# A change to a kernel

A Trainium2 kernel in raw Bass. Each change is traced through the code before it is run; then its result is given, and at the end why.

## The inputs

From the reference program:

~~~python
D_MODEL = 2048
BATCH = 1
SEQ = 256
DEPTH = 1
GRID_W = 64
N_META = 16
EPS = 1e-6
NEG_INF = -1e30
NA_HEADS = 8
NA_HEAD_DIM = 128
NA_WIN_ROWS = 8
NA_WIN_COLS = 16
NA_COL_BLOCK = 16
NA_KEY_COLS = NA_COL_BLOCK + NA_WIN_COLS
MLA_HEADS = 8
MLA_Q_RANK = 512
MLA_KV_RANK = 256
MLA_NOPE_DIM = 128
MLA_ROPE_DIM = 64
MLA_V_DIM = 128
MLA_QK_DIM = MLA_NOPE_DIM + MLA_ROPE_DIM
ROPE_THETA = 10000.0
Q_BLOCK = 128
D_FF = 5632
CONV_W = 3
NA_WIDTH = NA_HEADS * NA_HEAD_DIM
MLA_WIDTH = MLA_HEADS * MLA_V_DIM
D_MIX = NA_WIDTH + MLA_WIDTH
IN_COLS = 3 * NA_WIDTH + MLA_Q_RANK + MLA_KV_RANK + MLA_ROPE_DIM
IN_SPLITS = [NA_WIDTH, 2 * NA_WIDTH, 3 * NA_WIDTH, 3 * NA_WIDTH + MLA_Q_RANK, 3 * NA_WIDTH + MLA_Q_RANK + MLA_KV_RANK]
HEAD_DIM = 128
MOBA_HEADS = 8
MOBA_BLOCK = 256
MOBA_TOPK = 3
MOBA_Q_CHUNK = 32
SB_HEADS = 8
SB_Q_BLOCK = 128
POOL_WINDOWS = (2, 4, 8, 16)
POOL_GROUPS = len(POOL_WINDOWS)
POOL_GROUP = 256
POOL_WIDTH = POOL_GROUP * POOL_GROUPS
N_BRANCH = 3
def setup_inputs(seed=0):
    out = dict(first_inputs(seed))
    for name, value in second_inputs(seed + 1).items():
        if name != "x":
            out[name + "_2"] = value
    return out
def setup_inputs(seed=0):
    import zlib
    import numpy as np
    out = dict(_drawn_inputs(seed))
    spreads = {}
    factors = {'conv_b': 8.0,
     'norm_mix_2': 6.208,
     'norm_ffn_2': 17.829,
     'pool_scale_2': 8.0,
     'norm_final_2': 7.919,
     'rel_bias_2': 4.884}
    for name, (base, spread) in spreads.items():
        noise = np.random.default_rng([zlib.crc32(name.encode()), seed]).standard_normal(out[name].shape)
        drawn = base * np.exp(spread * noise) if base else spread * noise
        out[name] = __import__('jax').numpy.asarray(drawn.astype(out[name].dtype))
    for name, factor in factors.items():
        out[name] = (out[name] * factor).astype(out[name].dtype)
    return out
~~~

## The kernel

This version passes the check below. Parts that the changes do not touch are left out, as marked.

~~~python
from contextlib import ExitStack
import numpy as np
import concourse.bass as bass
from concourse import mybir
F32 = mybir.dt.float32
F32R = mybir.dt.float32r
ACT = mybir.ActivationFunctionType
ALU = mybir.AluOpType
AX_X = mybir.AxisListType.X
P = 128
D = 2048
DB = D // P
META = 16
SEQ = 256
L = META + SEQ
Q0 = META - 2
NQ = L - Q0
# ... lines 18 to 23 left out
HEADS = 8
EPS = 1e-6
NEG = -1e30
FF = 5632
FFB = FF // P
# ... lines 29 to 33 left out
ROPE = 64
# ... lines 35 to 40 left out
GC = 512
# ... lines 42 to 45 left out
CD = DB // 2
CF = FFB // 2
CH = HEADS // 2
CC = DB // 4
VEC_SIZES = dict(mix_g=DB, ffn_g=DB, conv_w=3 * FFB, conv_b=FFB, cq_g=CQB, ckv_g=CKVB, na_q_g=1,
                 na_k_g=1, q_nope_g=1, q_rope_g=1, k_nope_g=1, k_rope_g=1, out_g=DB, mix2_g=DB,
                 ffn2_g=DB, final_g=DB, pool_scale=HEADS)
VEC = {name: sum(list(VEC_SIZES.values())[:i]) for i, name in enumerate(VEC_SIZES)}
NVEC = sum(VEC_SIZES.values())
# ... lines 55 to 57 left out
    def past(self, chunks, groups):
        return At(self.n + chunks, self.g + groups)
class Turn:
    def __init__(self, at, i, chunks, groups):
        assert chunks % RING == 0
        self.first, self.i, self.chunks, self.groups = at, i, chunks, groups
def chunks_behind(at, j=0):
    return at.n + j if isinstance(at, At) else at.i * at.chunks + (at.first.n + j)
def groups_behind(at, per, j=0):
    return at.g * per + j if isinstance(at, At) else at.i * (at.groups * per) + (at.first.g * per + j)
def shifted(at, chunks, groups):
    if isinstance(at, At):
        return at.past(chunks, groups)
    return Turn(at.first.past(chunks, groups), at.i, at.chunks, at.groups)
# ... lines 72 to 77 left out
def build(nc, hT, wts, vecs, ident, ones, tril, triu, cos_sin, na_bias, relT, onehot,
# ... lines 79 to 82 left out
    with ExitStack() as ctx:
        def sb(name, shape, dt=F32):
            return ctx.enter_context(nc.sbuf_tensor(name, shape, dt))
        def sem(name):
            return ctx.enter_context(nc.semaphore(name))
# ... lines 88 to 93 stand in the diff
        vec = sb("vec", [P, NVEC])
        ident_s = sb("ident_s", [P, P])
# ... lines 96 to 102 left out
        quad_a, quad_b = quads[:, 0], quads[:, 1]
# ... lines 104 to 108 left out
        def at(name, offset, shape, dt=F32):
            return nc.alloc_sbuf_tensor_at(name, shape, dt, offset=arena + offset)
# ... lines 111 to 126 left out
        T0 = 73984
# ... lines 128 to 152 left out
        dist = quad_a[0:HEADS].rearrange("p e n -> p (e n)")[:, 0:DISTS + 1]
        onehot_s = at("onehot_s", T0 + 2048, [BUCKETS, DISTS + 1])
        neg_s = at("neg_s", T0 + 4096, [HEADS, DISTS + 1])
# ... lines 156 to 166 stand in the diff
        pool_b = at("pool_b", 14 * 1024, [P, 2, SEQ])
        SBN = 3 * P
        sbz = at("sbz", 16384, [P, SBN])
        sbl = at("sbl", 17920, [P, SBN])
        sbs = at("sbs", 19456, [P, SBN])
        sbsl = at("sbsl", 19456, [P, SBN], F32R)
        sbkv = at("sbkv", 22016, [P, 2, SEQ])
# ... lines 174 to 186 stand in the diff
        cos_s, sin_s, kpe, kpe_sq = (tab[:, k, :] for k in range(4))
        kpe_g = quad_b[0:ROPE, 3, :]
# ... lines 189 to 206 left out
        act_hi, act_ready = sem("act_hi"), sem("act_ready")
# ... lines 208 to 215 left out
        m_sum, m_hi, m_ready = sem("m_sum"), sem("m_hi"), sem("m_ready")
        hg_ready, out_ready, stored = sem("hg_ready"), sem("out_ready"), sem("stored")
        STEPS = ("sqn", "sq", "sqa", "vc", "sums", "rs", "qk", "vtp", "vt", "scores", "sx", "exp", "p", "pt", "ptc", "ptd", "pv", "out", "done")
        S = {k: {s: sem(f"{k}_{s}") for s in STEPS} for k in ("na", "mla", "moba")}
        SB = {s: sem(f"sb_{s}") for s in ("copy", "z", "zs", "ln", "sp", "sh", "sl", "cum", "u", "exp", "a", "pv", "out", "done")}
# ... lines 221 to 238 left out
        MLA = Att("mla", QR, QT, L, KR, float(MLA_QK) ** -0.5, sx, pt, vt, osq, small, ss)
        MOBA = Att("moba", P, SEQ // P, SEQ, P, float(P) ** -0.5, sx, pt,
# ... lines 241 to 248 left out
        AT_OUTA = AT_OUTB.past(4 * CH, 4)
        AT_FFN = AT_OUTA.past(4 * CH, 4)
        AT_DOWN = AT_FFN.past(11 * 2 * CD, 22)
        AT_IN2 = AT_DOWN.past(4 * CF, 4)
# ... lines 253 to 258 left out
        AT_FFN2 = AT_OUT2.past(4 * CD, 4)
# ... lines 260 to 285 left out
        def flat(ap):
            return ap.rearrange("p e n -> p (e n)")
        def in_turn(ap):
            return ap.rearrange("p (s a) -> p a s", s=2)
        def halves(ap):
            return ap.rearrange("p (s a) -> p s a", s=2)
        def bank(ob, n, rows=slice(0, P), first=0):
# ... lines 293 to 298 stand in the diff
            return acc[:, ob, 0:2 * SEQ].rearrange("p (k a s) -> p s a k", k=2, s=2)
        def weights_in_turn(ap):
            return ap.rearrange("p (s a) -> p a s", s=2)
        def token_bank(t):
# ... lines 303 to 308 stand in the diff
            return raw[:, slot, :].rearrange("p (k c) -> p k c", c=ROPE)
        block = ctx.enter_context(nc.Block())
        @block.sync
        def _(sp):
# ... lines 313 to 315 left out
            sp.dma_start(vec[:], vecs).then_inc(vec_landed, 16)
# ... lines 317 to 351 left out
        def _(pool):
# ... lines 353 to 390 left out
            for g, w in enumerate(WINDOWS):
                u = qkvu[:, 6 * HEADS + 2 * g:6 * HEADS + 2 * g + 2, :]
                src, step = u, 1
                while step < w:
                    dst = pool_b[:] if step in (2, 8) else pool_a[:]
                    then(pool.tensor_copy(dst[:, :, 0:step], src[:, :, 0:step]))
                    then(pool.tensor_tensor(dst[:, :, step:SEQ], src[:, :, step:SEQ], src[:, :, 0:SEQ - step], ALU.add))
                    src, step = dst, 2 * step
# ... lines 399 to 407 left out
        def _(act):
            def high_part(at, j):
# ... lines 410 to 413 left out
                if is_rope_keys(at, j):
                    act.activation(kpe_w[:, :, 0:ROPE], rope_keys(slot_of(at, j)), ACT.Copy).then_inc(hi_ready, 1)
                    return
                act.activation(whi[:, slot_of(at, j), :], raw[:, slot_of(at, j), :], ACT.Copy).then_inc(hi_ready, 1)
# ... lines 418 to 420 left out
            def inv_rms(dst, src, n_features, wait, wait_n, done):
# ... lines 422 to 424 left out
                act.activation(dst, dst, ACT.Exp, scale=-0.5).then_inc(done, 1)
            def residual(at, b0, gain, cols, dst_cols, chunks, evicted):
                high_parts(at, chunks, 2)
                high_parts(shifted(at, chunks, 1), 2)
# ... lines 429 to 436 stand in the diff
            def exponentials(a, hd):
                act.wait_ge(a.s["sx"], hd + 1)
                src, scale = (aux, a.scale) if a is MLA else (a.sx, 1.0)
# ... lines 440 to 445 left out
            def copy_transposed(a, hd):
                act.wait_ge(a.s["pt"], hd + 1)
                r = a.kt[0][2]
                if a is not MOBA:
                    act.activation(a.pt[0:r, 0:2, 0:a.nq], aux[0:r, 0:2, 0:a.nq], ACT.Copy).then_inc(a.s["ptc"], 1)
# ... lines 451 to 458 left out
            def outputs(a, hd, dst, gain):
                act.wait_ge(a.s["pv"], hd + 1)
                scale = vec[:, bass.ds(hd + gain, 1)]
# ... lines 462 to 471 left out
            def mla_rope_squares(hd):
                act.activation(sqr[:], flat(qrope[:, bass.ds(hd, 1), :]), ACT.Square)
                act.activation(qg[:], flat(qrope[:, bass.ds(hd, 1), :]), ACT.Copy,
                               scale=vec[0:ROPE, VEC["q_rope_g"]:VEC["q_rope_g"] + 1]).then_inc(MLA.s["sq"], 1)
# ... lines 476 to 511 left out
            def latent(at, k0, blocks, gain, c0):
                act.wait_ge(bank_free, groups_behind(at, 4, 4 + 4))
                for k in range(blocks):
                    act.activation(lath[:, k0 + k, c0:L], quad_a[:, k, c0:L], ACT.Copy,
                                   scale=vec[:, gain + k:gain + k + 1])
# ... lines 517 to 599 left out
            act.activation(by_column(rs_a[:, 2:NQ]), in_columns(osq_na[:, 2:NQ]), ACT.Exp, scale=-0.5).then_inc(rs_ready, 1)
# ... lines 601 to 603 left out
            def norm_in_first_group(at, k, done=0):
                high_parts(at, CD - 1, done)
                inv_rms(rstd[:], aux[:, 3, 0:L], D, ss_sum, k, rs_ready)
                high_part(at, CD - 1)
            def ffn(start, turn0, k, before_silu, done, wide):
                def turn(at, i, first):
                    norm_in_first_group(at, k, first) if first else high_parts(at, CD, 2)
                    high_parts(shifted(at, CD, 1), before_silu)
                    act.wait_ge(silu_in, i + (turn0 + 1))
                    act.activation(quad_b[:, :, 0:SEQ], quad_b[:, :, 0:SEQ], ACT.Silu).then_inc(silu_out, 1)
# ... lines 614 to 620 stand in the diff
            ffn(AT_FFN, 0, 4, 3, 2, lambda i: i + (WIDE_FFN + 1))
            with act.Fori(0, 2) as i:
                for k in range(2):
                    residual(shifted(Turn(AT_DOWN, i, 2 * CF, 2), k * CF, k), i * 8 + 4 * k, "mix2_g", slice(META, L),
# ... lines 625 to 629 left out
            def values_by_token(at, dst):
                act.wait_ge(block_done, groups_behind(at, 3, 1))
                for t in range(2):
                    if t == 1:
                        act.wait_ge(chunk_used, chunks_behind(at, CD))
                    act.activation(dst[:, :, t * P:(t + 1) * P].rearrange("p (s e) d -> p s e d", e=2), token_values(t),
                                   ACT.Copy, scale=roots[:, t:t + 1]).then_inc(bank_free, 2)
# ... lines 637 to 642 left out
            def moba_head(at, i, by_token):
                act.activation(mq[:], qkvu[:, 0:3 * HEADS, :].rearrange("p (s e) n -> p s e n", e=HEADS)
                               [:, :, bass.ds(i, 1), :].rearrange("p s e n -> p s (e n)"), ACT.Copy)\
                    .then_inc(MOBA.s["qk"], 1)
                for j in range(CD):
                    high_part(at, j)
                    if j == 1:
                        exponentials(MOBA, i)
                    elif j == 3:
# ... lines 652 to 658 stand in the diff
                with act.Fori(first, last) as i:
                    moba_head(Turn(AT_IN2S, i, CD, 1), i, by_token)
            def gate(evicted, count):
                act.wait_ge(evicted, count)
                act.activation(quad_a[:, :, 0:SEQ], quad_a[:, :, 0:SEQ], ACT.Sigmoid).then_inc(gate_out, 1)
            act.wait_ge(MOBA.s["done"], HEADS + 1)
            act.wait_ge(tables_landed, 48)
            act.activation(ones_r[:], ones_s[:], ACT.Copy)
            act.activation(tril_r[:], tril_s[:], ACT.Copy).then_inc(tri_ready, 1)
            with act.Fori(0, 4) as i:
                at = Turn(AT_MERGEA, i, CD + CH, 2)
                for j in range(CD + CH):
                    hd, step = i * 2 + j // 6, j % 6
                    if step == 0:
                        act.activation(sbkv[:], qkvu[:, 4 * HEADS:6 * HEADS, :].rearrange("p (s e) n -> p s e n", e=HEADS)
                                       [:, :, bass.ds(hd, 1), :].rearrange("p s e n -> p s (e n)"), ACT.Copy)\
                            .then_inc(SB["copy"], 1)
                    high_part(at, j)
                    if step == 0:
                        act.wait_ge(SB["zs"], hd + 1)
# ... lines 679 to 682 left out
                        act.activation(sbl[:], sbl[:], ACT.Ln, bias=1.0).then_inc(SB["ln"], 1)
                    elif j in (3, CD + 2):
                        act.wait_ge(SB["u"], hd + 1)
# ... lines 686 to 692 stand in the diff
                        act.wait_ge(SB["sp"], hd + 1)
                        act.activation(sbsh[:], sbs[:], ACT.Copy).then_inc(SB["sh"], 1)
                    if j == CD:
                        act.preload_act_table_set(LN_EXP)
            def merge(start, wide):
                with act.Fori(0, 4) as i:
                    at = Turn(start, i, CD + CH, 2)
                    high_parts(at, CD, 2)
                    high_parts(shifted(at, CD, 1), 2)
                    gate(group_out, i * 2 + (wide + 1))
                    high_parts(shifted(at, CD, 1), CH, 2)
# ... lines 704 to 710 stand in the diff
                high_part(AT_MERGEB, g)
# ... lines 712 to 718 stand in the diff
                residual(Turn(AT_OUT2, i, CD, 1), i * 4, "ffn2_g", slice(META, L), slice(0, SEQ), CD,
                         i + (WIDE_OUT2 + 1))
# ... lines 721 to 723 left out
            def times_final_g(b):
                act.activation(h[:, b, META:L], h[:, b, META:L], ACT.Copy,
                               scale=vec[:, VEC["final_g"] + b:VEC["final_g"] + b + 1]).then_inc(hg_ready, 1)
# ... lines 727 to 742 left out
        def _(dve):
# ... lines 744 to 760 left out
            def times_rms(at, chunks, dst, cols, scale=None):
                scale = rstd if scale is None else scale
# ... lines 763 to 786 left out
            def residual(at, b0, chunks, gain, cols, dst_cols, xh0, sq0, scale=None):
                low_parts(at, chunks - AHEAD if sq0 is None else chunks, 2)
                if sq0 is None:
                    for ob in range(4):
                        wait_block(at, chunks, ob)
                        hb = halves(h[:, b0 + ob, cols])
                        dve.tensor_tensor(hb, bank(ob, SEQ), hb, ALU.add)
                        dve.drain()
                        dve.tensor_tensor(hb, bank(ob, SEQ, first=SEQ), hb, ALU.add).then_inc(bank_free, 1)
# ... lines 796 to 798 left out
                if scale is not None:
                    for ob in range(4):
                        wait_block(at, chunks, ob)
# ... lines 802 to 808 left out
                dve.tensor_tensor(hq, hq, quad_a[:, :, 0:n], ALU.add).then_inc(group_out, 1)
                low_part(following, 1)
                for ob in range(4):
# ... lines 812 to 821 stand in the diff
                R, T, K = a.rows, a.tiles, a.keys
# ... lines 823 to 851 left out
            def outputs(a, hd, hi, lo, gain):
                dve.wait_ge(a.s["out"], hd + 1)
                scale = vec[:, bass.ds(hd + gain, 1)]
# ... lines 855 to 862 left out
                dve.tensor_tensor(a.ss[:, Q0:L], a.ss[:, Q0:L], a.osq[:], ALU.add).then_inc(a.s["done"], 1)
# ... lines 864 to 911 left out
                dve.sem_inc(a.s["done"], 1)
# ... lines 913 to 994 left out
            for j in range(6 * CD):
                hd, step = j // 6, j % 6
                na = hd - 4
                def evict_group():
                    if j % CD == CD - 1:
                        half, part = divmod(j // CD, 3)
                        c0 = 0 if part else Q0
# ... lines 1002 to 1086 left out
            def ffn(start, turn0, k, conv, done):
                c0 = Q0 if conv else META
                nt = L - c0
                def turn(at, i, done=2):
                    low_parts(at, CD, done)
                    if conv:
                        dve.wait_ge(rs_ready, k)
                        times_rms(at, CD, lambda ob: quad_a[:, ob, 0:nt], slice(c0, L))
                    else:
                        sums_times_rms(at, CD, quad_b[:, :, 0:SEQ], (shifted(at, CD, 1), 0), k)
                    dve.drain()
                    if conv:
                        for tap in range(3):
                            low_part(shifted(at, CD, 1), tap)
                            if tap:
                                dve.drain()
                            for ob in range(4):
                                w = vec[:, bass.ds(i * 4 + (VEC["conv_w"] + tap * FFB + ob), 1)]
                                src = quad_a[:, ob, 1 + tap:1 + tap + SEQ]
                                if tap == 0:
                                    last = dve.tensor_scalar(quad_b[:, ob, 0:SEQ], src, w,
                                                             vec[:, bass.ds(i * 4 + (VEC["conv_b"] + ob), 1)],
                                                             ALU.mult, ALU.add)
                                else:
                                    last = dve.scalar_tensor_tensor(quad_b[:, ob, 0:SEQ], src, w, quad_b[:, ob, 0:SEQ],
                                                                    ALU.mult, ALU.add)
                        last.then_inc(silu_in, 1)
                    else:
                        dve.sem_inc(silu_in, 1)
                    at = shifted(at, CD, 1)
                    low_parts(at, CD - 2, 3 if conv else 1)
                    dve.wait_ge(silu_out, i + (turn0 + 1))
                    dve.tensor_tensor(quad_b[:, :, 0:SEQ], quad_b[:, :, 0:SEQ],
                                      rstd[:, META:L].unsqueeze(1).to_broadcast([P, 4, SEQ]), ALU.mult)
                    low_parts(at, CD, CD - 2)
                    product, following = quad_a[:, :, 0:SEQ], shifted(at, CD, 1)
                    sum_parts(at, CD, product, (following, 0))
# ... lines 1124 to 1131 stand in the diff
                dve.memset(ss[:], 0.0)
            ffn(AT_FFN, 0, 4, True, 2)
# ... lines 1134 to 1146 left out
            def moba_head(at, i, by_token):
                for j in range(CD):
                    low_part(at, j)
                    if j == 0:
                        scaled_scores(MOBA, i, bias2, (bias_landed, i * MOBA_LOADS + (16 * NA_DMAS * HEADS + MOBA_LOADS)))
                    elif j == 2:
# ... lines 1153 to 1160 stand in the diff
            for first, last, by_token in MOBA_TURNS:
                with dve.Fori(first, last) as i:
                    moba_head(Turn(AT_IN2S, i, CD, 1), i, by_token)
            def gates(at):
                sums_times_rms(at, CD, quad_a[:, :, 0:SEQ])
            def branch(at, gate_n, dst, ahead):
                sum_parts(at, CH, dst, ahead)
                dve.wait_ge(gate_out, gate_n)
                dve.tensor_tensor(dst, dst, quad_a[:, :, 0:SEQ], ALU.mult).then_inc(group_out, 1)
            def first_branch(at, i):
                dve.wait_ge(gate_out, i + 1)
                for ob in range(4):
                    wait_block(at, CH, ob)
                    dve.tensor_tensor(halves(flat(msum[:, bass.ds(i * 4 + ob, 1), :])), bank(ob, SEQ),
                                      halves(quad_a[:, ob, 0:SEQ]), ALU.mult).then_inc(bank_free, 1)
            def masked_exponentials(hd):
                dve.wait_ge(SB["exp"], hd + 1)
# ... lines 1178 to 1181 left out
            with dve.Fori(0, 4) as i:
                start = Turn(AT_MERGEA, i, CD + CH, 2)
                for j in range(CD + CH):
# ... lines 1185 to 1191 left out
                    if step == 0:
                        dve.wait_ge(SB["z"], hd + 1)
                        dve.tensor_scalar(sbz[:], aux[:, 0, 0:SBN], float(P) ** -0.5, None, ALU.mult).then_inc(SB["zs"], 1)
                    elif step == 1:
                        dve.wait_ge(SB["ln"], hd + 1)
# ... lines 1197 to 1200 left out
                        last.then_inc(SB["sp"], 1)
                        dve.scalar_tensor_tensor(sbz[:], sbz[:], 0.0, sbl[:], ALU.min, ALU.subtract)
                        dve.drain()
                    if j in (1, CD):
                        dve.wait_ge(SB["sh"], hd + 1)
                        dve.tensor_tensor(sbsl[:], sbs[:], sbsh[:].bitcast(F32), ALU.subtract).then_inc(SB["sl"], 1)
                    elif j in (3, CD + 2):
                        dve.wait_ge(SB["cum"], hd + 1)
                        dve.tensor_tensor(sbz[:], sbz[:], aux[:, 2, 0:SBN], ALU.subtract).then_inc(SB["u"], 1)
                    elif j == 4:
# ... lines 1211 to 1218 stand in the diff
                    low_parts(at, CD, 2)
                    gates(at)
                    at = shifted(at, CD, 1)
# ... lines 1222 to 1224 left out
                    mq4 = msum[:, bass.ds(i * 4, 4), :]
                    last = dve.tensor_tensor(mq4, mq4, quad_b[:, :, 0:SEQ], ALU.add)
                    if start is AT_MERGEB:
                        last.then_inc(m_sum, 1)
# ... lines 1229 to 1235 stand in the diff
            for g in range(2):
                low_part(AT_MERGEB, g)
# ... lines 1238 to 1245 stand in the diff
                residual(Turn(AT_OUT2, i, CD, 1), i * 4, CD, "ffn2_g", slice(META, L), slice(0, SEQ),
                         lambda b: i * 4 + (3 * DB + b), i + 13)
            ffn(AT_FFN2, 11, 6, False, 2)
# ... lines 1249 to 1257 left out
        def _(pe):
            def wide_chunk(at, j, chunks, x, x_hi, halfway=None):
                slot = slot_of(at, j)
                pe.wait_ge(lo_ready, chunks_behind(at, j + 1))
                for ob in range(4):
                    if halfway and ob == 2:
                        halfway()
                    if j == 0:
                        pe.wait_ge(bank_free, groups_behind(at, 4, ob + 1))
                    for t in range(2):
                        c = t * GC + ob * P
                        kt = 2 * j + t
                        def low():
                            return pe.matmul(acc[:, ob, 0:SEQ], wlo[:, slot, c:c + P], x_hi(kt), start=False, stop=False)
                        def high(first, final):
                            return pe.matmul(acc[:, ob, 0:2 * SEQ], whi[:, slot, c:c + P], x(kt), start=first, stop=final)
                        if kt < 2 * chunks - 1:
                            high(kt == 0, False)
                            last = low()
                        else:
                            low()
                            last = high(False, True)
# ... lines 1280 to 1299 stand in the diff
            def chunk(at, j, chunks, x_hi, x_lo, n, blocks=4, width=P, row=GC, per_chunk=2, halfway=None):
                slot = slot_of(at, j)
                pe.wait_ge(lo_ready, chunks_behind(at, j + 1))
                for ob in range(blocks):
                    if halfway and ob == 2:
                        halfway()
                    if j == 0:
                        pe.wait_ge(bank_free, groups_behind(at, 4, ob + 1))
                    dst = acc[:, ob, 0:n]
                    for t in range(per_chunk):
                        c = t * row + ob * width
                        hi, lo = whi[:, slot, c:c + width], wlo[:, slot, c:c + width]
                        kt = j * per_chunk + t
                        pe.matmul(dst, hi, x_hi(kt), start=kt == 0, stop=False)
                        pe.matmul(dst, hi, x_lo(kt), start=False, stop=False)
                        last = pe.matmul(dst, lo, x_hi(kt), start=False, stop=kt == chunks * per_chunk - 1)
                    if j == chunks - 1 and ob < blocks - 1:
                        last.then_inc(block_done, 1 if ob < blocks - 2 else 5 - blocks)
                last.then_inc(chunk_used, 1)
            def group(at, chunks, *args, waits={}, **kwargs):
                for j in range(chunks):
                    if j in waits:
                        pe.wait_ge(*waits[j])
                    (wide_chunk if len(args) == 2 else chunk)(at, j, chunks, *args, **kwargs)
# ... lines 1324 to 1326 left out
            def norm_in_first_group(at, xs, x0):
                for j in range(CD):
                    if j % 2 == 0:
                        pe.wait_ge(x_ready, x0 + j // 2 + 1)
                    (wide_chunk if len(xs) == 2 else chunk)(at, j, CD, *xs)
                    if j == CD - 3:
                        token_sums(x_ready, x0 + 4)
# ... lines 1334 to 1340 left out
            def weigh_values(a, hd):
# ... lines 1342 to 1344 left out
                if a is NA:
# ... lines 1346 to 1350 left out
                    product(2, NA_KEYS - 2 * P, 2 * QR, NQ, False, True).then_inc(a.s["pv"], 1)
# ... lines 1352 to 1357 left out
            def transpose_values(src, tiles):
                for kt, k, nk in tiles:
                    last = pe.transpose(aux[0:nk, 3, kt * P:kt * P + P], src[:, k:k + nk], ident_s[:])
# ... lines 1361 to 1372 stand in the diff
                return lambda kt: in_turn(t[:, kt, Q0:L])
# ... lines 1374 to 1484 left out
            for hd in range(4, HEADS):
# ... lines 1486 to 1490 left out
                for j in range(CH):
                    chunk(at, j, CH, xq(mixbh), xq(mixbl), NQ, halfway=finish_head if j == 3 else None)
                    if j == 0:
                        na_scores(hd)
                        pe.wait_ge(MLA.s["done"], HEADS + 1)
# ... lines 1496 to 1501 left out
            for j in range(CH):
                pe.wait_ge(NA.s["done"], 2 * j + 3)
                if j == 2:
                    token_sums(ss_ready, 2, ss_na)
# ... lines 1506 to 1517 stand in the diff
            def down(start, a0):
# ... lines 1519 to 1538 stand in the diff
                        for t, n in enumerate(MOBA.spans):
                            last = pe.matmul(aux[:, t, 0:n], mq[:, 0, t * P:(t + 1) * P], mq[:, 1, 0:n], start=True, stop=True)
                        last.then_inc(MOBA.s["scores"], 1)
# ... lines 1542 to 1549 left out
            pe.wait_ge(MOBA.s["done"], HEADS + 1)
            with pe.Fori(0, 4) as i:
                start = Turn(AT_MERGEA, i, CD + CH, 2)
                for j in range(CD + CH):
                    hd, step = i * 2 + j // 6, j % 6
                    def cumulate():
                        pe.wait_ge(SB["sl"], hd + 1)
                        for part in (sbsh, sbsl):
                            pe.matmul(aux[:, 2, 0:SBN], tril_r[:], part[:, 0:SBN], start=part is sbsh, stop=False)
                        for part in (sbsh, sbsl):
# ... lines 1560 to 1568 stand in the diff
                        q = qkvu[:, bass.ds(hd + 3 * HEADS, 1), :]
                        pe.matmul(aux[:, 0, 0:SEQ], sbkv[:, 0, 0:P], flat(q), start=True, stop=True)
                        pe.matmul(aux[:, 0, SEQ:SBN], sbkv[:, 0, P:SEQ],
                                  flat(qkvu[:, bass.ds(hd + 3 * HEADS, 1), P:SEQ]), start=True, stop=True)\
                            .then_inc(SB["z"], 1)
                    elif j == 3:
                        cumulate()
                    elif step == 5:
                        pe.wait_ge(SB["a"], hd + 1)
                        pe.matmul(aux[:, 3, 0:SEQ], sbkv[:, 1, 0:P], sbl[:, 0:SEQ], start=True, stop=False)
                        pe.matmul(aux[:, 3, P:SEQ], sbkv[:, 1, P:SEQ], sbl[:, SEQ:SBN], start=False, stop=True)\
                            .then_inc(SB["pv"], 1)
# ... lines 1581 to 1587 stand in the diff
            for g in range(2):
                at = AT_POOL.past(g, 0)
                slot = slot_of(at, 0)
                pe.wait_ge(lo_ready, at.n + 1)
                for ob in range(4):
                    for t in range(2):
                        c = (ob // 2) * 512 + t * 256 + (ob % 2) * P
                        b = 4 * g + 2 * (ob // 2) + t
                        hi, lo = whi[:, slot, c:c + P], wlo[:, slot, c:c + P]
                        pe.matmul(pooled(g, ob), hi, in_turn(ph[:, b, :]), start=t == 0, stop=False)
                        pe.matmul(pooled(g, ob), hi, in_turn(pl[:, b, :]), start=False, stop=False)
                        last = pe.matmul(pooled(g, ob), lo, in_turn(ph[:, b, :]), start=False, stop=t == 1)
                last.then_inc(chunk_used, 1)
            merge(AT_MERGEB, ybs, (yb_ready, 2))
# ... lines 1602 to 1608 stand in the diff
            for ob in range(4):
                pe.wait_ge(sq_ready, 20 + ob)
                last = pe.matmul(aux[:, 3, META:L], ones_s[:], quad_b[:, ob, 0:SEQ], start=False, stop=ob == 3)
# ... lines 1612 to 1614 left out
def _chunks(w, c0, c1, rows=2, width=GC):
# ... lines 1616 to 1620 left out
def _layout(inputs):
    f = {k: np.asarray(v) for k, v in inputs.items()}
    one = {k: f[k][0] for k in ("w_in", "w_q_up", "w_kv_up", "w_out", "w_gate", "w_up", "w_down", "w_in_2", "w_pool_2",
                                "w_br_a_2", "w_br_b_2", "w_br_c_2", "w_out_2", "w_gate_2", "w_up_2", "w_down_2")}
    stream = []
    def groups(w, lo=0, hi=None):
# ... lines 1627 to 1675 left out
    cols = dict(
# ... lines 1677 to 1725 left out
def kernel(**inputs):
# ... lines 1727 to 1731 left out
    for name in _ARGS:
        a = np.ascontiguousarray(given[name])
        arrays[f"in_{name}"] = a
        args.append(nc.dram_tensor(f"in_{name}", a.shape, F32, kind="ExternalInput").ap())
# ... lines 1736 to 1740 left out
~~~

## The check

Each version is built for the chip and then run in the instruction-level simulator with its race detector on. The run must end, and the outputs must be finite and agree with the reference within bounds. A version can fail by a data race, a semaphore race, a deadlock, NaN or inf, wrong values, a read of memory that it has not written, or a refusal by the build. The simulator fills memory that was never written with NaN and refuses most reads of bytes that still belong to an earlier tile.

## Change 1, to the kernel above

~~~diff
--- before.py
+++ after.py
@@ -88,6 +88,8 @@
         h = sb("h", [P, DB, L])
         xs = sb("xs", [P, 2, DB, L], F32R)
         xh, xl = xs[:, 0], xs[:, 1]
+        xs2 = xs[:].rearrange("p k b n -> p (k b n)")[:, 0:DB * 2 * SEQ].rearrange("p (b s k a) -> p b s k a", s=2, k=2, a=P)
+        xh2, xl2 = xs2[:, :, :, 0], xs2[:, :, :, 1]
         raw = sb("raw", [P, RING, CE])
         whi = sb("whi", [P, RING, CE], F32R)
         wlo = sb("wlo", [P, RING, CE], F32R)
@@ -156,11 +158,11 @@
         relT_s = at("relT_s", T0 + 6144, [BUCKETS, HEADS])
         bias = at("bias", 26112, [P, 3, NA_WIDE])
         bias2 = at("bias2", T0 + 4352, [P, 2, SEQ])
-        acts = at("acts", 0, [P, 2, FFB, SEQ], F32R)
-        acth, actl = acts[:, 0], acts[:, 1]
+        acts = at("acts", 0, [P, FFB, 2, 2, P], F32R)
+        acth, actl = acts[:, :, :, 0], acts[:, :, :, 1]
         qkvu = at("qkvu", 0, [P, 56, SEQ])
-        yas = at("yas", 57344, [P, 2, HEADS, SEQ], F32R)
-        yah, yal = yas[:, 0], yas[:, 1]
+        yas = at("yas", 57344, [P, HEADS, 2, 2, P], F32R)
+        yah, yal = yas[:, :, :, 0], yas[:, :, :, 1]
         ph = at("ph", 0, [P, HEADS, SEQ], F32R)
         pl = at("pl", 8192, [P, HEADS, SEQ], F32R)
         pool_a = at("pool_a", 6 * 1024, [P, 2, SEQ])
@@ -174,13 +176,13 @@
         tril_s = at("tril_s", 24064, [P, P])
         triu_s = sb("triu_s", [P, P])
         invc = sb("invc", [P, 4, META])
-        ycs = at("ycs", 24576, [P, 2, HEADS, SEQ], F32R)
-        ych, ycl = ycs[:, 0], ycs[:, 1]
-        ybs = at("ybs", 40960, [P, 2, HEADS, SEQ], F32R)
-        ybh, ybl = ybs[:, 0], ybs[:, 1]
+        ycs = at("ycs", 24576, [P, HEADS, 2, 2, P], F32R)
+        ych, ycl = ycs[:, :, :, 0], ycs[:, :, :, 1]
+        ybs = at("ybs", 40960, [P, HEADS, 2, 2, P], F32R)
+        ybh, ybl = ybs[:, :, :, 0], ybs[:, :, :, 1]
         msum = at("msum", T0, [P, DB, SEQ])
-        ms = at("ms", T0 - 4 * DB * SEQ, [P, 2, DB, SEQ], F32R)
-        mh, ml = ms[:, 0], ms[:, 1]
+        ms = at("ms", 0, [P, DB, 2, 2, P], F32R)
+        mh, ml = ms[:, :, :, 0], ms[:, :, :, 1]
         result = at("result", T0, [P, DB, SEQ])
         acc = ctx.enter_context(nc.psum_tensor("acc", [P, 4, 512], F32))
         aux = ctx.enter_context(nc.psum_tensor("aux", [P, 4, 512], F32))
@@ -293,6 +295,10 @@
             return acc[rows, ob, first:first + n].rearrange("p (a s) -> p s a", s=2)
         def pooled(g, ob):
             return aux[:, 2 * g + ob // 2, ob % 2 * SEQ:(ob % 2 + 1) * SEQ]
+        def runs(ap):
+            return ap.rearrange("p e (s a) -> p e s a", a=P)
+        def run(ap):
+            return ap.rearrange("p e s a -> p (e s) a")
         def in_order(ap):
             return ap.rearrange("p (a s) -> p s a", s=2)
         def both_parts(ob):
@@ -303,6 +309,11 @@
             return 2 * t
         def token_values(t):
             return acc[:, token_bank(t), 0:GC].rearrange("p (e d s) -> p s e d", s=2, e=2)
+        def moved(x, x2, b, dst_cols, cols):
+            src = h[:, bass.ds(b, 1), cols]
+            if dst_cols == slice(0, SEQ):
+                return x2[:, bass.ds(b, 1)], runs(src)
+            return flat(x[:, bass.ds(b, 1), dst_cols]), flat(src)
         def is_rope_keys(at, j):
             return isinstance(at, At) and at.n + j == KPE_CHUNK
         def rope_keys(slot):
@@ -429,8 +440,7 @@
                 act.wait_ge(group_out, evicted)
                 for ob in range(4):
                     if gain is not None:
-                        act.activation(xh[:, bass.ds(b0 + ob, 1), dst_cols], h[:, bass.ds(b0 + ob, 1), cols],
-                                       ACT.Copy, scale=vec[:, bass.ds(b0 + (VEC[gain] + ob), 1)])\
+                        act.activation(*moved(xh, xh2, b0 + ob, dst_cols, cols), ACT.Copy, scale=vec[:, bass.ds(b0 + (VEC[gain] + ob), 1)])\
                             .then_inc(xh_ready, 1)
                 n = cols.stop - cols.start
                 act.activation(quad_b[:, :, 0:n], h[:, bass.ds(b0, 4), cols], ACT.Square).then_inc(sq_ready, 1)
@@ -614,7 +624,7 @@
                     high_parts(shifted(at, CD, 1), CD, before_silu)
                     high_parts(shifted(at, 2 * CD, 2), 2)
                     act.wait_ge(group_out, wide(i))
-                    act.activation(acth[:, bass.ds(i * 4, 4), :], quad_a[:, :, 0:SEQ], ACT.Copy).then_inc(act_hi, 1)
+                    act.activation(acth[:, bass.ds(i * 4, 4)], runs(quad_a[:, :, 0:SEQ]), ACT.Copy).then_inc(act_hi, 1)
                 turn(start, 0, done)
                 with act.Fori(1, 11) as i:
                     turn(Turn(start, i, 2 * CD, 2), i, 0)
@@ -652,7 +662,7 @@
                         copy_transposed(MOBA, i)
                     elif j == 5:
                         act.wait_ge(MOBA.s["pv"], i + 1)
-                        act.activation(flat(yah[:, bass.ds(i, 1), :]), aux[:, 3, 0:SEQ], ACT.Copy).then_inc(MOBA.s["out"], 1)
+                        act.activation(run(yah[:, bass.ds(i, 1)]), halves(aux[:, 3, 0:SEQ]), ACT.Copy).then_inc(MOBA.s["out"], 1)
                 if by_token:
                     values_by_token(at, qkvu[:, bass.ds(i * 4 + 3 * HEADS, 4), :])
             for first, last, by_token in MOBA_TURNS:
@@ -686,7 +696,7 @@
                         act.activation(sbl[:], sbz[:], ACT.Exp).then_inc(SB["exp"], 1)
                     elif step == 5:
                         act.wait_ge(SB["pv"], hd + 1)
-                        act.activation(flat(ych[:, bass.ds(hd, 1), :]), aux[:, 3, 0:SEQ], ACT.Copy).then_inc(SB["out"], 1)
+                        act.activation(run(ych[:, bass.ds(hd, 1)]), halves(aux[:, 3, 0:SEQ]), ACT.Copy).then_inc(SB["out"], 1)
                     if j == CD - 1:
                         gate(bank_free, groups_behind(at, 4, 4 + 4))
                     if j in (1, CD):
@@ -704,7 +714,7 @@
                     high_parts(shifted(at, CD + CH, 2), 2)
                     if start is AT_MERGEB:
                         act.wait_ge(m_sum, i + 1)
-                        act.activation(mh[:, bass.ds(i * 4, 4), :], msum[:, bass.ds(i * 4, 4), :], ACT.Copy).then_inc(m_hi, 1)
+                        act.activation(mh[:, bass.ds(i * 4, 4)], runs(msum[:, bass.ds(i * 4, 4), :]), ACT.Copy).then_inc(m_hi, 1)
             high_parts(AT_MERGEC, 2)
             merge(AT_MERGEC, WIDE_MERGEC)
             for g in range(2):
@@ -712,7 +722,7 @@
                 act.wait_ge(chunk_used, AT_POOL.n + g + 1)
                 for ob in range(4):
                     k = VEC["pool_scale"] + 4 * g + ob
-                    last = act.activation(halves(ybh[:, 4 * g + ob, :]), in_order(pooled(g, ob)), ACT.Copy, scale=vec[:, k:k + 1])
+                    last = act.activation(ybh[:, 4 * g + ob], in_order(pooled(g, ob)), ACT.Copy, scale=vec[:, k:k + 1])
                 last.then_inc(yb_hi, 1)
             merge(AT_MERGEB, WIDE_MERGEB)
             with act.Fori(0, 4) as i:
@@ -812,10 +822,10 @@
                     if gain is None:
                         break
                     dve.wait_ge(xh_ready, xh0(ob + 1))
-                    dve.scalar_tensor_tensor(
-                        flat(xl[:, bass.ds(b0 + ob, 1), dst_cols]), flat(h[:, bass.ds(b0 + ob, 1), cols]),
-                        vec[:, bass.ds(b0 + (VEC[gain] + ob), 1)],
-                        flat(xh[:, bass.ds(b0 + ob, 1), dst_cols]).bitcast(F32), ALU.mult, ALU.subtract)
+                    lo, hb = moved(xl, xl2, b0 + ob, dst_cols, cols)
+                    hi, _ = moved(xh, xh2, b0 + ob, dst_cols, cols)
+                    dve.scalar_tensor_tensor(lo, hb, vec[:, bass.ds(b0 + (VEC[gain] + ob), 1)], hi.bitcast(F32),
+                                             ALU.mult, ALU.subtract)
                 dve.wait_ge(sq_ready, sq0)
                 add_squares(n).then_inc(x_ready, 1)
             def scaled_scores(a, hd, bias=None, bias_ready=None):
@@ -1124,8 +1134,8 @@
                     dve.tensor_tensor(product, product, quad_b[:, :, 0:SEQ], ALU.mult).then_inc(group_out, 1)
                     low_part(following, 1)
                     dve.wait_ge(act_hi, i + (turn0 + 1))
-                    dve.tensor_tensor(actl[:, bass.ds(i * 4, 4), :], quad_a[:, :, 0:SEQ],
-                                      acth[:, bass.ds(i * 4, 4), :].bitcast(F32), ALU.subtract).then_inc(act_ready, 1)
+                    dve.tensor_tensor(actl[:, bass.ds(i * 4, 4)], runs(quad_a[:, :, 0:SEQ]),
+                                      acth[:, bass.ds(i * 4, 4)].bitcast(F32), ALU.subtract).then_inc(act_ready, 1)
                 turn(start, 0, done)
                 with dve.Fori(1, 11) as i:
                     turn(Turn(start, i, 2 * CD, 2), i)
@@ -1153,8 +1163,8 @@
                         probabilities(MOBA, i)
                     elif j == 5:
                         dve.wait_ge(MOBA.s["out"], i + 1)
-                        dve.tensor_tensor(flat(yal[:, bass.ds(i, 1), :]), aux[:, 3, 0:SEQ],
-                                          flat(yah[:, bass.ds(i, 1), :]).bitcast(F32), ALU.subtract)\
+                        dve.tensor_tensor(run(yal[:, bass.ds(i, 1)]), halves(aux[:, 3, 0:SEQ]),
+                                          run(yah[:, bass.ds(i, 1)]).bitcast(F32), ALU.subtract)\
                             .then_inc(MOBA.s["done"], 1)
                 if not by_token:
                     sums_times_rms(at, CD, qkvu[:, bass.ds(i * 4 + 3 * HEADS, 4), :])
@@ -1211,8 +1221,8 @@
                         masked_exponentials(hd)
                     elif step == 5:
                         dve.wait_ge(SB["out"], hd + 1)
-                        dve.tensor_tensor(flat(ycl[:, bass.ds(hd, 1), :]), aux[:, 3, 0:SEQ],
-                                          flat(ych[:, bass.ds(hd, 1), :]).bitcast(F32), ALU.subtract).then_inc(SB["done"], 1)
+                        dve.tensor_tensor(run(ycl[:, bass.ds(hd, 1)]), halves(aux[:, 3, 0:SEQ]),
+                                          run(ych[:, bass.ds(hd, 1)]).bitcast(F32), ALU.subtract).then_inc(SB["done"], 1)
             def merge(start, gate0):
                 with dve.Fori(0, 4) as i:
                     at = Turn(start, i, CD + CH, 2)
@@ -1229,7 +1239,7 @@
                     low_part(shifted(at, CH, 1), 1)
                     if start is AT_MERGEB:
                         dve.wait_ge(m_hi, i + 1)
-                        dve.tensor_tensor(ml[:, bass.ds(i * 4, 4), :], mq4, mh[:, bass.ds(i * 4, 4), :].bitcast(F32),
+                        dve.tensor_tensor(ml[:, bass.ds(i * 4, 4)], runs(mq4), mh[:, bass.ds(i * 4, 4)].bitcast(F32),
                                           ALU.subtract).then_inc(m_ready, 1)
             low_parts(AT_MERGEC, 2)
             merge(AT_MERGEC, 4)
@@ -1238,8 +1248,8 @@
                 dve.wait_ge(yb_hi, g + 1)
                 for ob in range(4):
                     k = VEC["pool_scale"] + 4 * g + ob
-                    last = dve.scalar_tensor_tensor(halves(ybl[:, 4 * g + ob, :]), in_order(pooled(g, ob)), vec[:, k:k + 1],
-                                                    halves(ybh[:, 4 * g + ob, :].bitcast(F32)), ALU.mult, ALU.subtract)
+                    last = dve.scalar_tensor_tensor(ybl[:, 4 * g + ob], in_order(pooled(g, ob)), vec[:, k:k + 1],
+                                                    ybh[:, 4 * g + ob].bitcast(F32), ALU.mult, ALU.subtract)
                 last.then_inc(yb_ready, 1)
             merge(AT_MERGEB, 8)
             with dve.Fori(0, 4) as i:
@@ -1280,20 +1290,19 @@
                     if j == chunks - 1 and ob < 3:
                         last.then_inc(block_done, 1)
                 last.then_inc(chunk_used, 1)
-            def token_chunk(at, j, chunks, first):
+            def token_chunk(at, j, chunks):
                 slot = slot_of(at, j)
                 pe.wait_ge(lo_ready, chunks_behind(at, j + 1))
                 for t in range(2):
                     if j == 0:
                         pe.wait_ge(bank_free, groups_behind(at, 4, token_bank(t) + 1))
                     dst = acc[:, token_bank(t), 0:GC]
-                    cols = slice(first + t * P, first + (t + 1) * P)
                     for k in range(2):
                         kt = 2 * j + k
                         hi, lo = (weights_in_turn(w[:, slot, k * GC:(k + 1) * GC]) for w in (whi, wlo))
-                        pe.matmul(dst, xh[:, kt, cols], hi, start=kt == 0, stop=False)
-                        pe.matmul(dst, xl[:, kt, cols], hi, start=False, stop=False)
-                        last = pe.matmul(dst, xh[:, kt, cols], lo, start=False, stop=kt == 2 * chunks - 1)
+                        pe.matmul(dst, xh2[:, kt, t], hi, start=kt == 0, stop=False)
+                        pe.matmul(dst, xl2[:, kt, t], hi, start=False, stop=False)
+                        last = pe.matmul(dst, xh2[:, kt, t], lo, start=False, stop=kt == 2 * chunks - 1)
                     if j == chunks - 1 and t == 0:
                         last.then_inc(block_done, 3)
                 last.then_inc(chunk_used, 1)
@@ -1361,12 +1370,15 @@
                 return last
             def x1(t):
                 return lambda kt: in_turn(t[:, kt, :])
-            def xq2(t):
-                return lambda kt: in_turn(t[:, kt, 0:SEQ])
-            def both(t, first=0):
-                cols = slice(first, first + SEQ)
-                return (lambda kt: t[:, :, kt, cols].rearrange("p k (s a) -> p k a s", s=2),
-                        lambda kt: in_turn(t[:, 0, kt, cols]))
+            def one(t):
+                return lambda kt: t[:, kt].rearrange("p s a -> p a s")
+            def both(t):
+                return (lambda kt: t[:, kt].rearrange("p s k a -> p (k a) s"),
+                        lambda kt: t[:, kt, :, 0].rearrange("p s a -> p a s"))
+            def both_behind_meta():
+                cols = slice(META, L)
+                return (lambda kt: xs[:, :, kt, cols].rearrange("p k (s a) -> p k a s", s=2),
+                        lambda kt: in_turn(xh[:, kt, cols]))
             def xq(t):
                 return lambda kt: in_turn(t[:, kt, 0:NQ])
             def xtail(t):
@@ -1506,12 +1518,10 @@
                 chunk(AT_OUTA, j, CH, xq(mixah), xq(mixal), NQ)
             with pe.Fori(1, 4) as i:
                 group(Turn(AT_OUTA, i, CH, 1), CH, xq(mixah), xq(mixal), NQ)
-            def ffn(start, c0, c1, n, x0):
+            def ffn(start, gate, up, x0):
                 def turn(at, first):
-                    gate = both(xs, c0) if n == SEQ else (
-                        lambda kt: in_turn(xh[:, kt, c0:c0 + n]), lambda kt: in_turn(xl[:, kt, c0:c0 + n]), n)
                     norm_in_first_group(at, gate, x0) if first else group(at, CD, *gate)
-                    group(shifted(at, CD, 1), CD, *both(xs, c1))
+                    group(shifted(at, CD, 1), CD, *up)
                 turn(start, True)
                 with pe.Fori(1, 11) as i:
                     turn(Turn(start, i, 2 * CD, 2), False)
@@ -1519,20 +1529,20 @@
                 for k in range(4):
                     group(start.past(k * CF, k), CF, *both(acts),
                           waits={0: (act_ready, a0 + 10), CF - 2: (act_ready, a0 + 11)} if k == 0 else {})
-            ffn(AT_FFN, Q0, META, NQ, 8)
+            ffn(AT_FFN, (xtail(xh), xtail(xl), NQ), both_behind_meta(), 8)
             down(AT_DOWN, 0)
-            norm_in_first_group(AT_IN2, both(xs), 12)
+            norm_in_first_group(AT_IN2, both(xs2), 12)
             with pe.Fori(1, 4) as i:
-                group(Turn(AT_IN2, i, CD, 1), CD, *both(xs))
+                group(Turn(AT_IN2, i, CD, 1), CD, *both(xs2))
             for g in range(4, 6):
                 for j in range(CD):
-                    token_chunk(AT_IN2.past(g * CD, g), j, CD, 0)
+                    token_chunk(AT_IN2.past(g * CD, g), j, CD)
             def moba_head(at, i, by_token):
                 for j in range(CD):
                     if by_token:
-                        token_chunk(at, j, CD, 0)
+                        token_chunk(at, j, CD)
                     else:
-                        wide_chunk(at, j, CD, *both(xs))
+                        wide_chunk(at, j, CD, *both(xs2))
                     if j == 0:
                         pe.wait_ge(MOBA.s["qk"], i + 1)
                         pe.wait_ge(MOBA.s["done"], i + 1)
@@ -1560,9 +1570,9 @@
                             last = pe.matmul(aux[:, 2, P:SEQ], ones_r[:], part[:, SEQ:SBN], start=False, stop=part is sbsl)
                         last.then_inc(SB["cum"], 1)
                     if j < CD:
-                        chunk(start, j, CD, xq2(xh), xq2(xl), SEQ)
+                        chunk(start, j, CD, one(xh2), one(xl2), SEQ)
                     else:
-                        chunk(shifted(start, CD, 1), j - CD, CH, x1(yah), x1(yal), SEQ,
+                        chunk(shifted(start, CD, 1), j - CD, CH, one(yah), one(yal), SEQ,
                               halfway=cumulate if j == CD + 2 else None)
                     if step == 0:
                         pe.wait_ge(SB["copy"], hd + 1)
@@ -1581,7 +1591,7 @@
             def merge(start, ys, ready):
                 with pe.Fori(0, 4) as i:
                     at = Turn(start, i, CD + CH, 2)
-                    group(at, CD, *both(xs))
+                    group(at, CD, *both(xs2))
                     group(shifted(at, CD, 1), CH, *both(ys), waits={0: ready})
             merge(AT_MERGEC, ycs, (SB["done"], HEADS))
             pe.wait_ge(pool_ready, 1)
@@ -1602,7 +1612,7 @@
             for i in range(4):
                 group(AT_OUT2.past(i * CD, i), CD, *both(ms),
                       waits={j: (m_ready, j // 2 + 1) for j in range(0, CD, 2)} if i == 0 else {})
-            ffn(AT_FFN2, 0, 0, SEQ, 16)
+            ffn(AT_FFN2, both(xs2), both(xs2), 16)
             down(AT_DOWN2, 11)
             pe.wait_ge(x_ready, 23)
             pe.matmul(aux[:, 3, META:L], ones_s[:], ss[:, META:L], start=True, stop=False)
~~~

### Trace

1. Hunks in order.
- Allocation: `xs2` views 8192 of the elements of `xs` as block, s, k, a. `acts`, `yas`, `ycs`, `ybs`, `ms` become `[P, n, 2, 2, P]`; `ms` moves from `T0 - 4 * DB * SEQ` to 0.
- Helpers: `runs`, `run`, `moved`.
- ACT: destinations of `residual`, `acth`, `yah`, `ych`, `mh`, `ybh`.
- DVE: the matching `xl`, `actl`, `yal`, `ycl`, `ml`, `ybl`.
- PE: `token_chunk` loses `first`; `one`, `both`, `both_behind_meta` replace `xq2` and the old `both`; `ffn` takes operand tuples; the callers follow. No semaphore and no PSUM bank changes.

2. Shape of `xs2`. `xs` has 2·16·272 = 8704 elements per partition. The slice takes `DB * 2 * SEQ` = 8192, and s=2, k=2, a=128 leave b=16. Block b starts at 512b; block 15 ends at 8192. In bounds. `xs2[:, :, :, 0]` picks k=0, giving [P, 16, 2, 128] with s step 256. Low parts sit at +128. Hi and lo are disjoint.

3. Does every writer agree with every reader on order? Old moving order at `both` was k, a, s with token s·128+a. New: `t[:, kt].rearrange("p s k a -> p (k a) s")`; k has step 128 over a of 128 steps of 1, so (k a) merges to 256 steps of 1, s has step 256. Sequence k, a, s again, 512 elements against `acc[:, ob, 0:2 * SEQ]`. `t[:, kt, :, 0]` is [P, s, a], turned to a, s: 256 elements against `acc[:, ob, 0:SEQ]`. The writer `runs` splits 256 tokens as s outer, a inner, so token s·128+a lands at 256s+a. They agree. `one(xh2)` and `one(yah)` give the old `in_turn` order.

4. Head outputs. `run(yah[:, bass.ds(i, 1)])` merges e (1, step 512) with s (2, step 256), which is mergeable, to [P, 2, 128]; `halves(aux[:, 3, 0:SEQ])` is [P, 2, 128]. i=0, 3, 7 write blocks 0, 3, 7 of 8. `ych` is the same by `hd`. `ybh[:, 4 * g + ob]` is [P, 2, 128] and `in_order(pooled(g, ob))` is p s a, the former `halves` shape. DVE subtracts through the same views.

5. Are the operands legal? `actl[:, ds(i*4,4)]` is [P, 4, 2, 128], partition plus three element dims; `runs(quad_a[:, :, 0:SEQ])` likewise. The Trainium skill's SBUF page gives an operand one start address and a 4-D element layout with partitions from dim 0; the DVE page names three 3-D patterns for tensor-tensor. Three free dims fit, and block and s also merge on the destination (512 = 2·256). `moved` gives [P, 1, 2, 128] on both sides. All SBUF inputs start at partition 0, so no quadrant difference. Each DVE instruction still has at most one PSUM tensor input: `aux` beside `yah`, `pooled` beside `ybh`.

6. Does the `xs2` alias overwrite bytes still being read in the other layout? The first FFN reads `xs` behind META through `both_behind_meta` and `xtail`. The first `xs2` writer is the DOWN residual on ACT, behind `act.wait_ge(group_out, evicted)`. That eviction follows completion of the first DOWN group, which PE issues after `ffn(AT_FFN, ...)`; the tensor engine page has matmuls start and complete in program order. So all FFN reads are over. DVE writes its low part after `xh_ready`. From there IN2, MOBA, MERGEA, MERGEC and MERGEB all read `xs2`. The next writer is OUT2's residual; OUT2 itself reads `ms`, and the merges lie behind it. Then FFN2 reads `both(xs2)` twice. Closed.

7. Which layout is written for FFN1? `dst_cols == slice(0, SEQ)` decides. The OUTA residual feeds readers at Q0:L, so its columns must differ, but its call is left out. The OUT2 call shows `slice(0, SEQ)` on DVE and ACT. ACT's DOWN call is cut after `slice(META, L),` and DVE's is left out; the old IN2 readers used `both(xs)` with first=0, which names columns 0:256 and fixes that argument. If `gain` is None nothing is written.

8. `ms` at 0: 16·2048 = 32768 bytes, ending below `ybs` at 40960. It overlaps `ph`, `pl` (0–16384), the sb buffers (16384–24064), `tril_s`, and `ycs` from 24576 up. Is any of these live in MERGEB? `mh` for i=0 covers 0–8192 after `act.wait_ge(m_sum, 1)`. DVE raises `m_sum` after summing banks of MERGEB's second group. PE's pool matmuls on `ph`, `pl` precede `merge(AT_MERGEB, ...)`, and MERGEC's reads of `ycs` precede those. i=3 covers 24576–32768, dead `ycs`. `sbz`, `sbl`, `sbs` were last used in MERGEA. `qkvu` fed MERGEA and the pool sums, whose result PE awaited by `pool_ready`. No live reader remains.

9. Old `ml` overlay `msum` exactly: 57600+16384 = 73984. Now `msum` and `ms` are disjoint, so DVE reading `mq4` and writing `ml` has no overlap. OUT2 waits `(m_ready, j // 2 + 1)` for j = 0, 2, 4, 6; at j=6 the wait is 4 and kt 12–15 are the blocks of i=3. At j=0, kt 0–3 are reached before the next wait, exactly the four blocks of i=0.

10. `acts`: 44·2048 = 90112 bytes, as before, now interleaved. Turn i writes 8192i to 8192i+8192; i=10 ends at 90112. For FFN2 turn 0 overwrites `ms` at 0–8192: the ACT copy waits `wide(i)` on `group_out`, raised after FFN2's up group, behind OUT2 on PE. DVE's own reads of `mh` precede that increment. DVE's `actl` waits `act_hi`. Safe. DOWN waits `act_ready, a0 + 10` at j=0 and `a0 + 11` at j = CF-2 = 20. kt 40–43 belong to turn 10; j=19 reaches kt 39. The split still holds.

11. After DOWN, `qkvu` (0–57344) and `yas` (57344–73728) are written only once IN2 or MOBA groups complete, hence after DOWN's reads. `bias2` at 78336–80384 lay in old low blocks 32–34, chunks j=16–17 of every DOWN group; now it lies in blocks 38–39, j=19. Does its DMA wait long enough? The lines with its wait are left out; in both layouts it must wait inside or after the last group, and only a wait tuned to chunk j=17 or j=18 would break. `result` overlaps blocks 36 and up; its writer is left out too, but the final sums need all four DOWN2 groups.

12. `token_chunk`: `xh2[:, kt, t]` is [P, 128], tokens t·128 on, the old columns for first=0, contiguous as before. Both call sites lost the fourth argument.

13. `ffn` tuples: FFN1 gate has three entries, so `len(args) == 2` is false and `chunk` runs with n=NQ; all others have two and use `wide_chunk`. `norm_in_first_group` tests `len(xs)` the same way. `xtail` visibly returns `in_turn(t[:, kt, Q0:L])`, equal to the old Q0:Q0+NQ. Residual's new `lo`, `hb`, `hi` are reassigned before use in each trip.

14. Weighing: orders, bounds and lifetimes agree at every printed place. The riskiest new access is `mh` over `ph`, `pl` and `ycs`, closed by `act.wait_ge(m_sum, i + 1)` behind PE's program order. The leftover doubt is the unseen `bias2` DMA wait and the omitted residual calls. The forecast is a pass.

Verdict before the run: it passes the check (chance of passing: 87 in 100).

### Result

The version failed with a data race.

~~~text
RaceCondition: Single-core race (core 0)
READ(qkvu_90) without proper synchronization with prior op WRITE(ycs_102) which is DVE instruction #1411, but this READ is only synchronized with DVE instructions through #1409.
Prior Instruction I-5704 : DVE TensorTensor out=[dt.float32r@ycs_102_set:R[DVE_tmp_5715][[4096, 128], [256, 2], [1, 128]]] in=[dt.float32@aux_set+1536:[[2048, 128], [1, 256]], dt.float32@ycs_102_set:R[DVE_tmp_5709][[4096, 128], [256, 2], [1, 128]]] op=AluOpType.subtract  update:S[sb_done]++1
Current Instruction I-13277 :  PE Matmult out=[dt.float32@aux_set:[[2048, 128], [1, 256]]] in=[dt.float32@qkvu_90_set:R[PE_tmp_13275][[14336, 128], [1, 256]], dt.float32@sbkv_100_set:[[512, 128], [1, 128]]] start_tensor_calc=True stop_tensor_calc=True tile_size=(128, 128) tile_position=(0, 0) 
~~~

## Trying a fix

The message sets PE's dynamic read of `qkvu`, the query against `sbkv` at step 0, against DVE's low part of a head in `ycs`; the read is ordered only through DVE #1409, and the write is #1411. Queries occupy `qkvu` blocks 24-31, bytes 24576-32767; keys occupy 32768-40959; `ycs` lies over both. Formerly head hd put `ych` over its own query and `ycl` over its own key, both already used. The new `[P, HEADS, 2, 2, P]` line puts head hd at 24576 + 2048·hd, over queries 2hd and 2hd+1 for hd < 4. Head 0 thus destroys query 1 before PE reads it; a wait alone would not restore it. A repair must confine each head to its two spent slots: s outermost does so and keeps k beside a.

~~~diff
--- before.py
+++ after.py
@@ -177,5 +177,5 @@
         triu_s = sb("triu_s", [P, P])
         invc = sb("invc", [P, 4, META])
-        ycs = at("ycs", 24576, [P, HEADS, 2, 2, P], F32R)
+        ycs = at("ycs", 24576, [P, 2, HEADS, 2, P], F32R)[:].rearrange("p s b k a -> p b s k a")
         ych, ycl = ycs[:, :, :, 0], ycs[:, :, :, 1]
         ybs = at("ybs", 40960, [P, HEADS, 2, 2, P], F32R)
@@ -697,5 +697,5 @@
                     elif step == 5:
                         act.wait_ge(SB["pv"], hd + 1)
-                        act.activation(run(ych[:, bass.ds(hd, 1)]), halves(aux[:, 3, 0:SEQ]), ACT.Copy).then_inc(SB["out"], 1)
+                        act.activation(ych[:, bass.ds(hd, 1)], runs(aux[:, 3:4, 0:SEQ]), ACT.Copy).then_inc(SB["out"], 1)
                     if j == CD - 1:
                         gate(bank_free, groups_behind(at, 4, 4 + 4))
@@ -1222,6 +1222,6 @@
                     elif step == 5:
                         dve.wait_ge(SB["out"], hd + 1)
-                        dve.tensor_tensor(run(ycl[:, bass.ds(hd, 1)]), halves(aux[:, 3, 0:SEQ]),
-                                          run(ych[:, bass.ds(hd, 1)]).bitcast(F32), ALU.subtract).then_inc(SB["done"], 1)
+                        dve.tensor_tensor(ycl[:, bass.ds(hd, 1)], runs(aux[:, 3:4, 0:SEQ]),
+                                          ych[:, bass.ds(hd, 1)].bitcast(F32), ALU.subtract).then_inc(SB["done"], 1)
             def merge(start, gate0):
                 with dve.Fori(0, 4) as i:
~~~

Head hd now writes only query slot hd and key slot hd, 1024 bytes each. Its query matmul and its copy into `sbkv` precede `pv`, hence both writes. `both(ycs)` still merges k with a, and s steps 2048 elements. Dropping `run` avoids merging e with that wider step; the operands remain three element dims. Size stays 16384 bytes and no count changes. The remaining risk is a later race that this one hid, such as over `ms` at 0. Chance of passing: 83 in 100.

The patched version passed the check.

The run confirms that `ycs` with s outermost at 24576 passes the race detector and the value check; the patched version was not run on a chip. It cures the fault: no head's output lands any more on a query that a later head still reads, and no wait was added. The try's "must confine each head to its two spent slots" is too strict: any bytes that nothing still has to read, and that nothing else writes before `ycs` is read, would do. It gives up only the contiguous 512-element block per head in `ycs`; s now steps 2048 elements. The switch from `run` to `runs` was not tested alone. The try's "remain three element dims" is wrong for these operands: the `run` views had two, as the message shows for `ycs`, and the new views have three, one of them of size 1. No other printed place needs mending: `yas` starts where `qkvu` ends, and `ybs`, which also lies over `qkvu`, is written behind MERGEA and PE's wait on `pool_ready`.

## Why change 1 failed

A write must not land on bytes still to be read; the rule follows from the code's addresses and the message. Before the change each head's output fell on rows that the same head had spent. `pe.wait_ge(SB["copy"], hd + 1)` orders ACT's earlier `ych` write before the next query read, but not DVE's subtract, so by the code a chip would compute wrong values too.

The trace in hindsight. The miss is in step 4, at "`ych` is the same by `hd`". That is true of the view shapes and block bounds, but the step never laid the head's bytes over `qkvu`. The printed `qkvu = at("qkvu", 0, [P, 56, SEQ])`, `ycs = at("ycs", 24576, ...)` and `q = qkvu[:, bass.ds(hd + 3 * HEADS, 1), :]` were enough to do so.

Step 8 rightly found `qkvu` dead by MERGEB, but no step asked what of it is still live in MERGEA, the loop in which `ych` and `ycl` are written. Step 14's "orders, bounds and lifetimes agree at every printed place" is therefore false. Step 5's "`moved` gives [P, 1, 2, 128] on both sides" holds only for `slice(0, SEQ)`; otherwise both sides are flat. The numbers recounted in steps 2, 9 and 10 hold.

To carry over. When the layout of a buffer that aliases live data changes, do not take its safety on trust: map the bytes that each loop trip writes onto the bytes that are still to be read after it, even if the total range is unchanged.
